# A change to a kernel

A Trainium2 kernel in raw Bass. Each change is traced through the code before it is run; then its result is given, and at the end why.

## The inputs

From the reference program:

~~~python
D_MODEL = 1024
BATCH = 1
SEQ = 512
DEPTH = 2
N_MEM = 256
N_EVEN = (DEPTH + 1) // 2
N_ODD = DEPTH // 2
ALPHA = (2.0 * DEPTH) ** 0.25
BETA = (8.0 * DEPTH) ** -0.25
LN_EPS = 1e-5
NEG = -1e30
POOL_WIDTH = D_MODEL // 2
POOL_WINDOWS = (2, 4, 8, 16)
POOL_GROUP = POOL_WIDTH // len(POOL_WINDOWS)
NSA_HEADS = 8
NSA_KV_HEADS = 2
NSA_HEAD_DIM = (D_MODEL // 2) // NSA_HEADS
NSA_GROUP = NSA_HEADS // NSA_KV_HEADS
CMP_BLOCK = 32
CMP_STRIDE = 16
SEL_BLOCK = 64
SEL_COUNT = 16
WINDOW = 512
Q_BLOCK = 128
N_BRANCH = 3
FORCE_SCORE = 1e4
ROPE_THETA = 500000.0
ROT_DIM = NSA_HEAD_DIM // 4
Q_WIDTH = NSA_HEADS * NSA_HEAD_DIM
KV_WIDTH = NSA_KV_HEADS * NSA_HEAD_DIM
GATE_WIDTH = NSA_HEADS * N_BRANCH
EVEN_SPLITS = (POOL_WIDTH, Q_WIDTH, GATE_WIDTH) + (KV_WIDTH,) * (2 * N_BRANCH)
EVEN_IN_WIDTH = sum(EVEN_SPLITS)
RNN_WIDTH = 1280
RNN_BLOCKS = 10
RNN_BLOCK_W = RNN_WIDTH // RNN_BLOCKS
CONV_WIDTH = 4
LRU_C = 8.0
X_HEADS = 4
X_HEAD_DIM = D_MODEL // X_HEADS
~~~

The reference program's inputs, by name, type and shape:

~~~text
x: float32 [1, 512, 1024]
mem: float32 [1, 256, 1024]
positions: int32 [1, 512]
e_w_in: float32 [1, 1024, 1816]
e_pool_w: float32 [1, 4, 128, 128]
e_pool_scale: float32 [1, 512]
e_cmp_pos_k: float32 [1, 32, 64]
e_cmp_pos_v: float32 [1, 32, 64]
e_cmp_wk: float32 [1, 2048, 64]
e_cmp_wv: float32 [1, 2048, 64]
e_w_out: float32 [1, 1024, 1024]
o_w_in: float32 [1, 1024, 2560]
o_conv_w: float32 [1, 4, 1280]
o_conv_b: float32 [1, 1280]
o_wa: float32 [1, 10, 128, 128]
o_ba: float32 [1, 1280]
o_wx: float32 [1, 10, 128, 128]
o_bx: float32 [1, 1280]
o_lambda: float32 [1, 1280]
o_w_out: float32 [1, 1280, 1024]
x_wq: float32 [2, 1024, 1024]
x_wkv: float32 [2, 1024, 2048]
x_wo: float32 [2, 1024, 1024]
f_w_up: float32 [2, 1024, 5632]
f_w_down: float32 [2, 2816, 1024]
ln_g: float32 [2, 3, 1024]
ln_b: float32 [2, 3, 1024]
~~~

## The kernel

This version passes the check below. Parts that the changes do not touch are left out, as marked.

~~~python
from contextlib import ExitStack
import numpy as np
import concourse.bass as bass
from concourse import mybir
F32 = mybir.dt.float32
F32R = mybir.dt.float32r
BF16 = mybir.dt.bfloat16
I32 = mybir.dt.int32
ALU = mybir.AluOpType
ACT = mybir.ActivationFunctionType
AX = mybir.AxisListType
P = 128
D = 1024
KT = D // P
SEQ = 512
TT = SEQ // P
MEM = 256
MT = MEM // P
# ... lines 19 to 23 left out
HEADS, KV_HEADS, HD = 8, 2, 64
GROUP = HEADS // KV_HEADS
GATES = HEADS * 3
CMP_BLOCK, CMP_STRIDE = 32, 16
NCMP = (SEQ - CMP_BLOCK) // CMP_STRIDE + 1
ROT = HD // 4
HALF = ROT // 2
RNN = 1280
RT = RNN // P
X_HEADS, X_HD = 4, D // 4
FFN = 2816
FT = FFN // P
PAD = 16
CONV = 4
COLS = 512
BANK = 512
# ... lines 40 to 49 left out
V_POSK, V_POSV = 0, CMP_BLOCK
# ... lines 51 to 61 left out
def shape_constants():
# ... lines 63 to 66 left out
    for g, w in enumerate(WINDOWS):
        c[:, C_PINV + g * PAD:C_PINV + (g + 1) * PAD] = 1.0 / np.minimum(np.arange(PAD) + 1, w)
    c[:, C_INVF:C_INVF + HALF] = np.float32(500000.0) ** (-np.arange(HALF, dtype=np.float32) * np.float32(2.0) / np.float32(ROT))
# ... lines 70 to 72 left out
        c[:, C_CMASK + t * 32:C_CMASK + (t + 1) * 32] = np.where(ends[None, :] <= tok[:, None], 0.0, NEG)
        c[:, C_ROWOK + t] = tok >= CMP_BLOCK - 1
    row = np.arange(P)
    c[:, C_SEL:C_SEL + KT] = row[:, None] % KT == np.arange(KT)
    c[:, C_LOW] = row // KT % 2
    c[:, C_LOW + 1] = 1 - 2 * c[:, C_LOW]
    return c
# ... lines 80 to 86 stand in the diff
    for l in range(DEPTH):
        if l:
            g += [("oin0", KT, 4, 0), ("oin1", KT, 4, 0), ("ra0", 0, 4, 0), ("ia0", 0, 4, 0)]
            g += [("oin2", KT, 4, 0), ("ra1", 0, 4, 0), ("ia1", 0, 4, 0)]
            g += [("oin3", KT, 4, 0), ("ra2", 0, 4, 0), ("oin4", KT, 4, 0)]
            g += [("oout0", RT, 0, 4), ("oout1", RT, 0, 4)]
        g += [(f"ln{l}0_0", 0, 4, 4), (f"ln{l}0_1", 0, 4, 4)]
        g += [(f"q{l}_0", KT, 4, 0), (f"q{l}_1", KT, 4, 0), (f"xattn{l}", 0, 0, 0)]
        g += [(f"xo{l}_0", 0, 4, 4), (f"xo{l}_1", 0, 4, 4)]
        g += [(f"wo{l}_0", KT, 0, 4), (f"wo{l}_1", KT, 0, 4)]
        if l == 0:
            g += [("k1_0", KT, 4, 0), ("k1_1", KT, 4, 0)]
        g += [(f"ln{l}1_0", 0, 4, 4), (f"ln{l}1_1", 0, 4, 4)]
        g += [(f"up{l}_{n}", KT, 2, 2) for n in range(FT // 2)]
        g += [(f"dn{l}_0", FT, 0, 4), (f"dn{l}_1", FT, 0, 4)]
        if l == 0:
            g += [("v1_0", KT, 2, 0), ("v1_1", KT, 2, 0)]
            g += [("ln02_0", 0, 4, 4), ("ln02_1", 0, 4, 4)]
    return g
PLAN = plan_groups()
INDEX = {name: i for i, (name, _, _, _) in enumerate(PLAN)}
CHUNK0 = {name: sum(k for _, k, _, _ in PLAN[:i]) for name, i in INDEX.items()}
ACT_BEFORE = {name: sum(a for _, _, a, _ in PLAN[:i]) for name, i in INDEX.items()}
# ... lines 110 to 116 left out
BRANCHES = ("sel", "win", "cmp")
UNIT_HEADS = [8, 4, 2, 2]
UNITS = [u for qb in range(TT) for u in
# ... lines 120 to 124 left out
def unit_blocks(u):
    qb, b, _, heads = UNITS[u]
    return [(kb, r) for kb in range(1 if b == "cmp" else qb + 1) for r in range(heads)]
PT_BEFORE = [sum((len(unit_blocks(v)) + 3) // 4 for v in range(u)) for u in range(len(UNITS) + 1)]
def hybrid_trunk(nc, a, out):
    ctx = ExitStack()
    with ctx:
        def at(name, shape, dt, offset):
            return nc.alloc_sbuf_tensor_at(name, shape, dt, offset=offset)
# ... lines 134 to 146 left out
        v_mem, o_v = place("v_mem", [P, MT, D], F32)
# ... lines 148 to 157 left out
        weight, _ = place("weight", [P, 2, HEADS], F32)
        gates, _ = place("gates", [P, TT, GATES], F32)
        kcT, _ = place("kcT", [P, KV_HEADS, NCMP], F32)
        vc_tok, _ = place("vc_tok", [NCMP, KV_HEADS * HD], F32)
        trig, _ = place("trig", [P, 2, TT + 1, HALF], F32)
        lru_c, _ = place("lru_c", [P, 2, RT], F32)
        bias_sel, _ = place("bias_sel", [2 * KT, KT], F32R)
        ln_g, o_ln = place("ln_g", [P, D], F32)
        ln_b, _ = place("ln_b", [P, D], F32)
        bias_raw, _ = place("bias_raw", [2 * KT, P], F32)
        bias_hi, _ = place("bias_hi", [2 * KT, P], F32R)
        bias_rows, _ = place("bias_rows", [2 * KT, P], F32R)
        cur[0] = o_ln + 10 * 2 * P * 4
        m0 = cur[0]
        mem_hi, _ = place("mem_hi", [P, KT, MEM], F32R)
        mem_lo, _ = place("mem_lo", [P, KT, MEM], F32R)
        G = cur[0]
# ... lines 175 to 199 stand in the diff
        rows_ps = at("rows_ps", [4, P], F32, G + 9216)
        rows_rg = at("rows_rg", [V_END - V_CONVW, P], F32, G + 9728)
        pos_i = at("pos_i", [P, TT + 1], I32, G + 16384)
        pos_f = at("pos_f", [P, TT + 1], F32, G + 16416)
        ang = at("ang", [P, 4, (TT + 1) * HALF], F32, G + 16448)
        q_x = at("q_x", [P, KT, SEQ], F32, G)
        px = at("px", [P, 2, X_HEADS, MEM], F32, G + 16384)
        pxT = at("pxT", [P, MT, X_HEADS, SEQ], F32, G + 24576)
        silu = at("silu", [P, 2, SEQ], F32, o_v)
        gf = at("gf", [P, 2, SEQ], F32, o_v + 4096)
# ... lines 210 to 226 left out
        ps = ctx.enter_context(nc.psum_tensor("ps", [P, 8, BANK], F32))
        def sem(name):
            return ctx.enter_context(nc.semaphore(name))
        w_landed = [sem(f"w_landed{i}") for i in range(RING)]
        s_x = [sem(f"s_x{t}") for t in range(TT)]
        s_consts, s_mem, s_rows, s_pos = sem("s_consts"), sem("s_mem"), sem("s_rows"), sem("s_pos")
        s_cmpw, s_poolw, s_lnp, s_wgates, s_posb = sem("s_cmpw"), sem("s_poolw"), sem("s_lnp"), sem("s_wgates"), sem("s_posb")
        s_out = sem("s_out")
        w_rounded, w_split, w_used = sem("w_rounded"), sem("w_split"), sem("w_used")
        filled = sem("filled")
        evac_a, evac_d = sem("evac_a"), sem("evac_d")
        a_chain, d_chain = sem("a_chain"), sem("d_chain")
# ... lines 239 to 244 stand in the diff
        x_scored, x_maxed, x_exped, x_scaled = sem("x_scored"), sem("x_maxed"), sem("x_exped"), sem("x_scaled")
        x_turned, xpt_d, xpt_a = sem("x_turned"), sem("xpt_d"), sem("xpt_a")
        ln_var, ln_sd, ln_coef, x_ready = sem("ln_var"), sem("ln_sd"), sem("ln_coef"), sem("x_ready")
        tile_turned, x_whole, x_whole_pool = sem("tile_turned"), sem("x_whole"), sem("x_whole_pool")
        bias_ready = sem("bias_ready")
        g_hi_ready, g_ready = sem("g_hi_ready"), sem("g_ready")
        conv_ready, ta_ready, m2_ready, mult_ready, h_ready = sem("conv_ready"), sem("ta_ready"), sem("m2_ready"), sem("mult_ready"), sem("h_ready")
        y_full, y_hi_ready, y_ready = sem("y_full"), sem("y_hi_ready"), sem("y_ready")
        sp_ready, sp_exp, lru_ready, pads_ready, keep_ready = sem("sp_ready"), sem("sp_exp"), sem("lru_ready"), sem("pads_ready"), sem("keep_ready")
# ... lines 254 to 300 left out
        def _(sp):
# ... lines 302 to 345 left out
            sp.wait_ge(filled, TURNED["ra2"])
# ... lines 347 to 362 left out
        def _(pool):
            for half in (0, 1):
                pool.dma_start(rows_posk[:, half, :], a["e_cmp_pos_k"][0]).then_inc(s_rows, 16)
                pool.dma_start(rows_posv[:, half, :], a["e_cmp_pos_v"][0]).then_inc(s_rows, 16)
# ... lines 367 to 371 left out
            for c in range(len(CHUNKS)):
                s, n = c % RING, WIDTH[c]
                pool.wait_ge(w_rounded, c + 1)
                nc.gpsimd.tensor_tensor(w_lo[:, s, :n], w_raw[:, s, :n], w_hi[:, s, :n].bitcast(F32),
                                        ALU.subtract).then_inc(w_split, 1)
# ... lines 377 to 380 left out
        def group_filled(eng, name):
            if PLAN[INDEX[name]][1]:
                eng.wait_ge(w_used, CHUNK0[name] + PLAN[INDEX[name]][1])
            else:
                eng.wait_ge(filled, TURNED[name])
        def probs_of(u, r):
            n = unit_width(u)
# ... lines 388 to 393 stand in the diff
        def quarter(p):
            return p.rearrange("p (k s) -> p k s", s=P)
        @block.tensor
        def _(pe):
            def begin(name):
                i = INDEX[name]
                if i >= 2:
                    before = PLAN[i - 2][0]
                    evacuated(before)
                return 4 * (i % 2)
            def evacuated(name):
                if ACT_AFTER[name]:
                    pe.wait_ge(evac_a, ACT_AFTER[name])
                if DVE_AFTER[name]:
                    pe.wait_ge(evac_d, DVE_AFTER[name])
            def passes(outp, k, steps, w, x, w_first):
                for n, (i, j) in enumerate(((0, 0), (0, 1), (1, 0))):
# ... lines 411 to 414 left out
            def turn(out_, in_, n=P):
                return nc.tensor.transpose(out_, in_, ident[0:n, 0:n])
            def turn_tokens(name, tok, tiles):
                b0 = begin(name)
# ... lines 419 to 421 left out
                last.then_inc(filled, 1)
            fm = (fm_hi, fm_lo)
            mem = (mem_hi, mem_lo)
            def product(name, act, tokens, feature_major, col0=(0, P, 2 * P, 3 * P), ready=None, order=None):
                b0, steps = begin(name), PLAN[INDEX[name]][1]
# ... lines 427 to 450 left out
            b0 = begin("small")
            pe.wait_ge(s_rows, 16 * 10)
            turn(ps[:, b0, V_POSK:V_POSK + CMP_BLOCK], rows_posk[:, :, :].rearrange("l a d -> l (a d)"), CMP_BLOCK)
            turn(ps[:, b0, V_POSV:V_POSV + CMP_BLOCK], rows_posv[:, :, :].rearrange("l a d -> l (a d)"), CMP_BLOCK)
            turn(ps[:, b0, V_PSCALE:V_PSCALE + 4], rows_ps[:, :], 4)
            turn(ps[:, b0, V_CONVW:V_END], rows_rg[:, :], V_END - V_CONVW).then_inc(filled, 1)
# ... lines 457 to 460 left out
            product("ein1", fm, SEQ, False)
            product("ein2", fm, SEQ, False)
            product("ein3", fm, SEQ, True, (0, GATES, GATES + P))
            product("k0_0", mem, MEM, True)
            b0 = begin("mix")
            pe.wait_ge(s_poolw, 16)
            pe.wait_ge(pooled_ready, 4)
# ... lines 468 to 479 stand in the diff
                for g in range(KV_HEADS):
                    for t in range(TT):
                        last = turn(ps[:, b0 + 2 * b + g, t * P:(t + 1) * P],
                                    kdup[:, b, t, g, :, :].rearrange("p a d -> p (a d)"))
            last.then_inc(filled, 1)
            b0 = begin("cmp")
            pe.wait_ge(rawpos_ready, 4)
            pe.wait_ge(s_cmpw, 64)
            for n in (0, 1):
                for g in range(KV_HEADS):
                    half = slice(g * HD, (g + 1) * HD)
                    for l in range(CMP_BLOCK):
                        src = raw_pos[half, n, l // CMP_STRIDE, l:l + (NCMP - 1) * CMP_STRIDE + 1:CMP_STRIDE]
                        nc.tensor.matmul(ps[0:NCMP, b0 + g, n * HD:(n + 1) * HD], src, cmp_w[half, n, l, :],
                                         start=(l == 0), stop=(l == CMP_BLOCK - 1))
            for t in range(TT):
                last = turn(ps[:, b0 + 2, t * GATES:(t + 1) * GATES], gateT[:, t * P:(t + 1) * P], GATES)
            last.then_inc(filled, 1)
            product("k0_1", mem, MEM, True)
            b0 = begin("tkc")
            pe.wait_ge(kcdup_ready, 1)
            for g in range(KV_HEADS):
                last = turn(ps[:, b0 + g, 0:NCMP], kc_dup[:, g, :, :].rearrange("p a d -> p (a d)"), NCMP)
            last.then_inc(filled, 1)
            evacuated("tkc")
            pe.wait_ge(tables_ready, 3)
            def scores(u):
                qb, b, h0, heads = UNITS[u]
                b0 = 2 * (u % 2)
                if b == "cmp":
                    for i in (0, 1):
                        nc.tensor.matmul(ps[:, b0 + i, 0:P].rearrange("p (r n) -> p r n", n=32)[:, :, 0:NCMP], ident_b[:, :],
# ... lines 512 to 527 stand in the diff
            def turn_probs(u):
                qb, b, h0, heads = UNITS[u]
                pe.wait_ge(exped, u + 1)
                blocks = unit_blocks(u)
                n = NCMP if b == "cmp" else P
                for j in range(0, len(blocks), 4):
                    i = PT_BEFORE[u] + j // 4
                    if i >= 2:
                        pe.wait_ge(pt_d, i - 1)
                    for jj, (kb, r) in enumerate(blocks[j:j + 4]):
                        p = probs_of(u, r)[:, kb * P:kb * P + n]
                        last = nc.tensor.matmul(ps[0:n, 4 + i % 2, jj * P:(jj + 1) * P], p, ident, start=True, stop=True,
                                                is_transpose=True if n == P else None)
                    last.then_inc(turned, 1)
            def weigh(u):
                qb, b, h0, heads = UNITS[u]
# ... lines 544 to 547 left out
                for r in range(heads):
                    g = (h0 + r) // GROUP
                    mine = [(i, kb) for i, (kb, rr) in enumerate(blocks) if rr == r]
                    for i, kb in mine:
                        if b == "cmp":
                            p, v = probsT[0:NCMP, u % 2, i, :], vc_tok[:, g * HD:(g + 1) * HD]
                        else:
                            c0 = 256 * BRANCHES.index(b) + P + g * HD
# ... lines 556 to 567 left out
            b0 = 4 * (INDEX["to"] % 2)
# ... lines 569 to 571 left out
            last.then_inc(filled, 1)
# ... lines 573 to 576 left out
            for l in range(DEPTH):
                if l:
                    def recurrence_gates(n):
# ... lines 580 to 582 left out
                        for i, kind in enumerate(("ra", "ia")):
                            b0 = begin(f"{kind}{n}") if (n, i) != (2, 1) else b0 + tiles
# ... lines 585 to 587 left out
                            if (n, i) != (2, 0):
                                last.then_inc(filled, 1)
# ... lines 590 to 600 left out
                def turn_normed(i):
                    v = 3 * l + i
                    pe.wait_ge(bias_ready, v + 1)
                    for t in range(TT):
                        if t % 2 == 0:
                            b0 = begin(f"ln{l}{i}_{t // 2}")
                        pe.wait_ge(x_ready, TT * v + t + 1)
                        for half in (0, 1):
                            dst = ps[:, b0 + 2 * (t % 2) + half, :]
                            for kk in range(4):
                                k = 4 * half + kk
                                nc.tensor.matmul(dst[:, kk * P:(kk + 1) * P], x_res[:, t, k * P:(k + 1) * P], ident,
                                                 start=(kk == 0), stop=False, is_transpose=True, skip_group_check=True)
                            last = nc.tensor.matmul(dst.rearrange("p (k s) -> p k s", s=P), bias_rows[:, :],
                                                    bias_sel[:, 4 * half:4 * half + 4].unsqueeze(2).to_broadcast([2 * KT, 4, P]),
                                                    start=False, stop=True, skip_group_check=True)
                        last.then_inc(tile_turned, 1)
                    evacuated(f"ln{l}{i}_1")
# ... lines 619 to 628 stand in the diff
                def x_scores_again(u):
                    pe.wait_ge(x_exped, l * TT + u - 1)
                    x_scores(u, range(X_HEADS)).then_inc(x_scored, 1)
                def x_turn(u):
                    pe.wait_ge(x_scaled, l * TT + u + 1)
                    if u >= 2:
# ... lines 635 to 641 stand in the diff
                    pe.wait_ge(xpt_a, l * TT + u + 1)
                def x_weigh(b0, j, r, t0, t1):
                    for m in range(MT):
                        c0 = r * X_HD + (j % 2) * P
                        last = nc.tensor.matmul(ps[:, b0 + j, t0 * P:t1 * P], v_mem[:, m, c0:c0 + P], pxT[:, m, r, t0 * P:t1 * P],
                                                start=(m == 0), stop=(m == MT - 1))
                    return last
                evacuated(f"q{l}_0")
                x_scores(0, (0, 1))
                x_scores(1, (0, 1))
                evacuated(f"q{l}_1")
                x_scores(0, (2, 3)).then_inc(x_scored, 1)
                x_scores(1, (2, 3)).then_inc(x_scored, 1)
                x_scores_again(2)
                x_turn(0)
                x_scores_again(3)
                x_turn(1)
# ... lines 659 to 674 stand in the diff
                if l == 0:
                    product("k1_0", mem, MEM, True)
                    product("k1_1", mem, MEM, True)
                turn_normed(1)
                for n in range(FT // 2):
                    product(f"up{l}_{n}", fm, SEQ, True)
                product(f"dn{l}_0", (g_hi, g_lo), SEQ, False, ready=lambda k: pe.wait_ge(g_ready, l * FT + k + 1))
                product(f"dn{l}_1", (g_hi, g_lo), SEQ, False)
                if l == 0:
                    product("v1_0", mem, MEM, False)
                    product("v1_1", mem, MEM, False)
                    turn_normed(2)
        @block.scalar
        def _(act):
# ... lines 689 to 694 left out
            def round_weights(last):
                for c in range(rounded[0], min(last, len(CHUNKS))):
# ... lines 697 to 700 left out
                    nc.scalar.activation(w_hi[:, s, :n], w_raw[:, s, :n], ACT.Copy).then_inc(w_rounded, 1)
# ... lines 702 to 705 left out
            def filled_by(name):
                round_weights(CHUNK0[name] + PLAN[INDEX[name]][1] + RING - 1)
                group_filled(act, name)
# ... lines 709 to 712 left out
            def copy_turned(name, hi, j):
                nc.scalar.activation(fm_target(hi, name, j), quarter(bank(name, j)), ACT.Copy).then_inc(evac_a, 1)
            def keys_evac(l, n):
                filled_by(f"k{l}_{n}")
                for j in range(4):
                    nc.scalar.activation(k_mem[:, 4 * n + j, :], bank(f"k{l}_{n}", j)[:, :MEM], ACT.Copy).then_inc(evac_a, 1)
            for name in ("x0", "x1"):
                group_filled(act, name)
                for j in range(4):
                    copy_turned(name, fm_hi, j)
            filled_by("small")
            nc.scalar.activation(chan[:, :], bank("small", 0)[:, 0:V_END], ACT.Copy).then_inc(evac_a, 1)
# ... lines 725 to 727 left out
            act.wait_ge(sp_ready, 1)
            nc.scalar.activation(lru_c[:, 1, :], lru_c[:, 0, :], ACT.Exp).then_inc(sp_exp, 1)
            act.wait_ge(pads_ready, 1)
            filled_by("ein0")
            for j in range(4):
                nc.scalar.activation(pool_in[:, j, PAD:], bank("ein0", j), ACT.Copy).then_inc(evac_a, 1)
# ... lines 734 to 743 stand in the diff
                nc.scalar.activation(raw_cmp[:, n, :], bank("ein3", 1 + n), ACT.Copy).then_inc(evac_a, 1)
            keys_evac(0, 0)
            filled_by("mix")
# ... lines 747 to 758 stand in the diff
            nc.scalar.activation(kc_tok[:, :, :], cmp_banks[:, :, 0:HD], ACT.Copy).then_inc(evac_a, 1)
            nc.scalar.activation(vc_tok[:, :].rearrange("n (g d) -> n g d", d=HD), cmp_banks[:, :, HD:2 * HD], ACT.Copy).then_inc(evac_a, 1)
            nc.scalar.activation(gates[:, :, :].rearrange("p t c -> p (t c)"), bank("cmp", 2)[:, 0:TT * GATES], ACT.Copy).then_inc(evac_a, 1)
            keys_evac(0, 1)
            filled_by("tkc")
            for g in range(KV_HEADS):
                nc.scalar.activation(kcT[:, g, :], bank("tkc", g)[:, 0:NCMP], ACT.Copy).then_inc(evac_a, 1)
            def exps(u):
                qb, b, h0, heads = UNITS[u]
                act.wait_ge(maxed, u + 1)
                for r in range(heads):
                    hh = h0 + r
                    n, c0 = NCMP if b == "cmp" else (qb + 1) * P, r // 2 * unit_width(u)
                    last = nc.scalar.activation(probs_of(u, r)[:, :n], ps[:, 2 * (u % 2) + hh % 2, c0:c0 + n], ACT.Exp,
# ... lines 773 to 779 left out
            for t in range(TT):
                nc.scalar.activation(fm_hi[:, 4:8, t * P:(t + 1) * P], quarter(bank("to", t)), ACT.Copy).then_inc(evac_a, 1)
            def values_evac(l):
                for n in (0, 1):
                    filled_by(f"v{l}_{n}")
                    for m in range(MT):
                        nc.scalar.activation(v_mem[:, m, 512 * n:512 * (n + 1)], bank(f"v{l}_{n}", m), ACT.Copy).then_inc(evac_a, 1)
            def norm(l, i, spread):
# ... lines 788 to 793 left out
                for t in range(TT):
# ... lines 795 to 799 left out
                    nc.scalar.activation(x_res[:, t, :], x_res[:, t, :], ACT.Copy, scale=lnc[:, 2, t:t + 1]).then_inc(x_ready, 1)
# ... lines 801 to 809 left out
            for l in range(DEPTH):
                if l:
                    def gelus(n):
                        first, tiles, name = GATE_SETS[n]
                        filled_by(name)
                        for j in range(tiles):
                            nc.scalar.activation(gelu[:, first + j, :], bank(name, j), ACT.Gelu_apprx_tanh).then_inc(evac_a, 1)
                    def y_rounded(n, meanwhile):
                        first, tiles, _ = GATE_SETS[n]
                        for j in range(tiles):
                            i = sum(s[1] for s in GATE_SETS[:n]) + j
                            act.wait_ge(y_full, i + 1)
                            nc.scalar.activation(y_hi[:, first + j, :], h[:, first + j, :], ACT.Copy).then_inc(y_hi_ready, 1)
# ... lines 823 to 826 left out
                    def x_evac(n):
# ... lines 828 to 832 left out
                        for j in range(tiles):
                            nc.scalar.activation(x_pad[:, n % 2, j, CONV - 1:], bank(name, b + j), ACT.Copy).then_inc(evac_a, 1)
                    def decays(n, meanwhile):
# ... lines 836 to 849 left out
                        act.wait_ge(evac_a, ACT_BEFORE[f"ra{n}"] + tiles)
# ... lines 851 to 857 left out
                        for j in range(tiles):
                            nc.scalar.activation(RA[n][:, j, :], RA[n][:, j, :], ACT.Exp,
                                                 scale=lru_c[:, 1, first + j:first + j + 1]).then_inc(ta_ready, 1)
# ... lines 861 to 885 left out
                for n in (0, 1):
                    filled_by(f"q{l}_{n}")
                    for j in range(4):
                        nc.scalar.activation(q_x[:, 4 * n + j, :], bank(f"q{l}_{n}", j), ACT.Copy, scale=X_HD ** -0.5).then_inc(evac_a, 1)
                def x_exps(u):
                    v = l * TT + u
                    act.wait_ge(x_maxed, v + 1)
                    if u >= 2:
# ... lines 894 to 905 stand in the diff
                x_exps(2)
                x_copy(1)
                x_exps(3)
                x_copy(2)
                x_copy(3)
                for n in (0, 1):
                    filled_by(f"xo{l}_{n}")
                    for j in range(4):
                        nc.scalar.activation(fm_hi[:, 4 * n + j, :], bank(f"xo{l}_{n}", j), ACT.Copy).then_inc(evac_a, 1)
# ... lines 915 to 919 left out
                for n in range(FT // 2):
                    name = f"up{l}_{n}"
                    filled_by(name)
                    for j in (0, 1):
                        if n:
                            act.wait_ge(evac_d, DVE_BEFORE[name] - 1 + j)
                        nc.scalar.activation(silu[:, j, :], bank(name, j), ACT.Silu).then_inc(evac_a, 1)
                    for j in (0, 1):
                        i = l * FT + 2 * n + j
                        act.wait_ge(evac_d, DVE_BEFORE[name] + j + 1)
                        nc.scalar.activation(g_hi[:, 2 * n + j, :], gf[:, j, :], ACT.Copy).then_inc(g_hi_ready, 1)
# ... lines 931 to 935 left out
        def _(dve):
# ... lines 937 to 941 left out
            def low_part(lo, full, hi, done):
                nc.vector.tensor_tensor(lo, full, hi.bitcast(F32), ALU.subtract).then_inc(done, 1)
            def turn_evac(name, hi, lo):
                for j in range(4):
                    dve.wait_ge(evac_a, ACT_BEFORE[name] + j + 1)
# ... lines 947 to 954 left out
            nc.vector.memset(pool_in[:, :, 0:PAD], 0.0).then_inc(pads_ready, 1)
# ... lines 956 to 1000 left out
            for g, win in enumerate(WINDOWS):
                dve.wait_ge(evac_a, ACT_BEFORE["ein0"] + g + 1)
# ... lines 1003 to 1008 left out
                settle(nc.vector.tensor_tensor(src[:, PAD:2 * PAD], src[:, PAD:2 * PAD],
                                               consts[:, C_PINV + g * PAD:C_PINV + (g + 1) * PAD], ALU.mult))
                settle(nc.vector.tensor_tensor(u[:, PAD:2 * PAD], src[:, PAD:2 * PAD], u[:, PAD:2 * PAD], ALU.subtract))
                nc.vector.scalar_tensor_tensor(out=u[:, 2 * PAD:], in0=src[:, 2 * PAD:], scalar=1.0 / win, in1=u[:, 2 * PAD:],
                                               op0=ALU.mult, op1=ALU.subtract).then_inc(pooled_ready, 1)
                dve.wait_ge(pooled_ready, g + 1)
            def rotate(x1, x2, cos, sin, tmp, done=None):
                t0, t1, t2 = tmp
                nc.vector.tensor_tensor(t0, x1, sin, ALU.mult)
                nc.vector.tensor_tensor(t1, x2, sin, ALU.mult)
                settle(nc.vector.tensor_tensor(t2, x1, cos, ALU.mult))
                settle(nc.vector.tensor_tensor(x2, x2, cos, ALU.mult))
                nc.vector.tensor_tensor(x1, t2, t1, ALU.subtract)
                last = nc.vector.tensor_tensor(x2, x2, t0, ALU.add)
                if done is None:
                    settle(last)
                else:
                    last.then_inc(done, 1)
# ... lines 1027 to 1036 stand in the diff
                    kh = kv_tok[:, t, 256 * b:256 * b + P].rearrange("p (g d) -> p g d", d=HD)
                    tmp = [rot_tmp[:, i, (b * TT + t) * 16:(b * TT + t + 1) * 16].rearrange("p (g d) -> p g d", d=HALF) for i in range(3)]
                    cs = [trig[:, i, t, :].unsqueeze(1).to_broadcast([P, KV_HEADS, HALF]) for i in (0, 1)]
                    rotate(kh[:, :, 0:HALF], kh[:, :, HALF:ROT], cs[0], cs[1], tmp)
                for t in range(TT):
                    src = kv_tok[:, t, 256 * b:256 * b + P].rearrange("p (g d) -> p g d", d=HD)
# ... lines 1043 to 1048 stand in the diff
                    c0 = (V_POSK, V_POSV)[n] + part * CMP_STRIDE
                    nc.vector.tensor_tensor(raw_pos[:, n, part, :].rearrange("p (b l) -> p b l", l=CMP_STRIDE),
                                            raw_cmp[:, n, :].rearrange("p (b l) -> p b l", l=CMP_STRIDE),
                                            chan[:, c0:c0 + CMP_STRIDE].unsqueeze(1).to_broadcast([P, SEQ // CMP_STRIDE, CMP_STRIDE]),
                                            ALU.add).then_inc(rawpos_ready, 1)
            for j in range(4):
# ... lines 1055 to 1063 stand in the diff
            nc.vector.tensor_copy(kc_dup[:, :, 1, :], kc).then_inc(kcdup_ready, 1)
            def row_max(u):
                qb, b, h0, heads = UNITS[u]
                dve.wait_ge(scored, u + 1)
                w, n = unit_width(u), NCMP if b == "cmp" else (qb + 1) * P
                s = ps[:, 2 * (u % 2):2 * (u % 2) + 2, 0:heads // 2 * w].rearrange("p i (r n) -> p i r n", n=w)[:, :, :, 0:n]
                m = negmax[:, u % 2, 0:heads].rearrange("p (r i) -> p i r", i=2)
                nc.vector.tensor_reduce(m, s, AX.X, ALU.max, negate=True).then_inc(maxed, 1)
            dve.wait_ge(evac_a, ACT_AFTER["cmp"])
# ... lines 1073 to 1075 left out
            for u, (qb, b, h0, heads) in enumerate(UNITS):
                n = NCMP if b == "cmp" else P
                blocks = unit_blocks(u)
                for j in range(0, len(blocks), 4):
                    i, m = PT_BEFORE[u] + j // 4, min(4, len(blocks) - j)
                    dve.wait_ge(turned, i + 1)
                    nc.vector.tensor_copy(probsT[0:n, u % 2, j:j + m, :].rearrange("p b q -> p (b q)"),
                                          ps[0:n, 4 + i % 2, 0:m * P]).then_inc(pt_d, 1)
# ... lines 1084 to 1096 left out
                if b == "cmp":
                    nc.vector.tensor_tensor(dst.rearrange("p (r d) -> p r d", d=HD), o, wb, ALU.mult).then_inc(o_evac, 1)
                    dve.wait_ge(o_evac, u + 1)
                else:
                    nc.vector.tensor_tensor(o_tmp[:, 0:heads * HD].rearrange("p (r d) -> p r d", d=HD), o, wb, ALU.mult).then_inc(o_evac, 1)
                    dve.wait_ge(o_evac, u + 1)
                    added += 1
                    nc.vector.tensor_tensor(dst, dst, o_tmp[:, 0:heads * HD], ALU.add).then_inc(o_ready, 1)
                    dve.wait_ge(o_ready, added)
            for t in range(TT):
                dve.wait_ge(evac_a, ACT_BEFORE["to"] + t + 1)
                low_part(fm_lo[:, 4:8, t * P:(t + 1) * P], quarter(bank("to", t)), fm_hi[:, 4:8, t * P:(t + 1) * P], evac_d)
            def add_residual(n, name, t):
# ... lines 1110 to 1112 left out
                nc.vector.scalar_tensor_tensor(out=xs, in0=xs, scalar=ALPHA, in1=bank(name, t), op0=ALU.mult,
                                               op1=ALU.add).then_inc(evac_d, 1)
            def half_stats(n, name, t):
                dve.wait_ge(evac_d, DVE_BEFORE[name] + t + 1)
# ... lines 1117 to 1156 left out
            for l in range(DEPTH):
                if l == 0:
                    norm(0, 0, ("eout0", "eout1"))
                if l:
# ... lines 1161 to 1164 left out
                    def conv(n):
                        first, tiles, name, b = RG_SETS[n]
                        for j in range(tiles):
                            dve.wait_ge(evac_a, ACT_BEFORE[name] + b + j + 1)
# ... lines 1169 to 1201 left out
                    def y_tile(n, j):
                        first, _, name = GATE_SETS[n]
                        dve.wait_ge(evac_a, ACT_BEFORE[name] + j + 1)
# ... lines 1205 to 1227 left out
                    recurrence(2)
                    for j in range(5):
                        if j < 4:
                            y_tile(2, j)
                        if j:
                            y_low(2, j - 1)
# ... lines 1234 to 1240 stand in the diff
                    wt = weight[:, u % 2, 0:X_HEADS]
                    settle(nc.vector.reciprocal(wt, rowsum[:, u % 2, 0:X_HEADS]))
                    nc.vector.tensor_tensor(px[:, u % 2, :, :], px[:, u % 2, :, :], wt.unsqueeze(2).to_broadcast([P, X_HEADS, MEM]),
# ... lines 1244 to 1250 stand in the diff
                x_scale(1)
                x_max(2)
                x_copy(0)
                x_scale(2)
                x_max(3)
                x_copy(1)
# ... lines 1257 to 1259 left out
                for n in (0, 1):
                    name = f"xo{l}_{n}"
                    for j in range(4):
                        dve.wait_ge(evac_a, ACT_BEFORE[name] + j + 1)
                        low_part(fm_lo[:, 4 * n + j, :], bank(name, j), fm_hi[:, 4 * n + j, :], evac_d)
                norm(l, 1, (f"wo{l}_0", f"wo{l}_1"))
                for n in range(FT // 2):
                    name = f"up{l}_{n}"
                    group_filled(dve, name)
                    for j in (0, 1):
                        i = l * FT + 2 * n + j
                        dve.wait_ge(evac_a, ACT_BEFORE[name] + j + 1)
# ... lines 1272 to 1274 left out
                        nc.vector.tensor_tensor(gf[:, j, :], silu[:, j, :], bank(name, 2 + j), ALU.mult).then_inc(evac_d, 1)
# ... lines 1276 to 1296 left out
~~~

## The check

Each version is built for the chip and then run in the instruction-level simulator with its race detector on. The run must end, and the outputs must be finite and agree with the reference within bounds. A version can fail by a data race, a semaphore race, a deadlock, NaN or inf, wrong values, a read of memory that it has not written, or a refusal by the build. The simulator fills memory that was never written with NaN and refuses most reads of bytes that still belong to an earlier tile.

## Change 1, to the kernel above

~~~diff
--- before.py
+++ after.py
@@ -80,7 +80,7 @@
 def plan_groups():
     g = [("x0", 0, 4, 4), ("x1", 0, 4, 4), ("small", 0, 1, 0)]
     g += [("ein0", KT, 4, 0), ("tm", 0, 4, 4), ("ein1", KT, 4, 0), ("ein2", KT, 4, 0), ("ein3", KT, 3, 0)]
-    g += [("k0_0", KT, 4, 0), ("mix", 0, 4, 4), ("tq", 0, 4, 0), ("tk", 0, 4, 0), ("cmp", 0, 3, 0), ("k0_1", KT, 4, 0), ("tkc", 0, 2, 0)]
+    g += [("k0_0", KT, 4, 0), ("mix", 0, 4, 4), ("tq0", 0, 2, 2), ("tq1", 0, 2, 2), ("tk", 0, 4, 4), ("cmp", 0, 3, 0), ("k0_1", KT, 4, 0), ("tkc", 0, 2, 0)]
     g += [("attn", 0, 0, 0), ("to", 0, 4, 4)]
     g += [("eout0", KT, 0, 4), ("eout1", KT, 0, 4)]
     g += [("v0_0", KT, 2, 0), ("v0_1", KT, 2, 0)]
@@ -175,25 +175,27 @@
         g_hi = at("g_hi", [P, FT, SEQ], F32R, G)
         g_lo = at("g_lo", [P, FT, SEQ], F32R, G + FT * SEQ * 4)
         assert G + 2 * FT * SEQ * 4 <= 229344, G + 2 * FT * SEQ * 4
-        q_tok = at("q_tok", [P, TT, 512], F32, G)
-        kv_tok = at("kv_tok", [P, TT, 512], F32, G + 8192)
-        qT = at("qT", [P, TT, SEQ], F32, G + 16384)
-        kT = at("kT", [P, 2, KV_HEADS, SEQ], F32, G + 24576)
-        kdup = at("kdup", [P, 2, TT, KV_HEADS, 2, HD], F32, G + 32768)
-        probs = at("probs", [P, 2, 2 * SEQ], F32, G + 40960)
-        raw_cmp = at("raw_cmp", [P, 2, SEQ], F32, G + 40960)
-        raw_pos = at("raw_pos", [P, 2, 2, SEQ], F32, G + 45056)
-        kc_tok = at("kc_tok", [NCMP, KV_HEADS, HD], F32, G)
-        kc_dup = at("kc_dup", [NCMP, KV_HEADS, 2, HD], F32, G + 512)
-        rot_tmp = at("rot_tmp", [P, 3, TT * HEADS * HALF], F32, G + 53248)
-        probsT = at("probsT", [P, 2, 2 * TT, P], F32, G + 57344)
-        o_tok = at("o_tok", [P, TT, 512], F32, G + 65536)
-        pool_in = at("pool_in", [P, 4, PAD + SEQ], F32, G + 57344)
-        pool_sum = at("pool_sum", [P, 2, PAD + SEQ], F32, G + 65792)
-        gateT = at("gateT", [GATES, SEQ], F32, G + 70016)
+        q_tok = at("q_tok", [P, TT, HEADS, 2, HD], F32R, G)
+        o_tok = at("o_tok", [P, TT, 512], F32, G)
+        o_tmp = at("o_tmp", [P, HEADS * HD], F32, G + 8192)
+        kc_tok = at("kc_tok", [NCMP, KV_HEADS, HD], F32, G + 12288)
+        kc_dup = at("kc_dup", [NCMP, KV_HEADS, 2, HD], F32, G + 12800)
+        kc_tmp = at("kc_tmp", [NCMP, 3, KV_HEADS * HALF], F32, G + 13824)
+        kv_tok = at("kv_tok", [P, TT, 512], F32, G + 16384)
+        qT = at("qT", [P, HEADS, SEQ], F32R, G + 24576)
+        pool_w = at("pool_w", [P, 4, P], F32, G + 24576)
+        kT_hi = at("kT_hi", [P, 2, KV_HEADS, SEQ], F32R, G + 40960)
+        kT_lo = at("kT_lo", [P, 2, KV_HEADS, SEQ], F32R, G + 49152)
+        pool_in = at("pool_in", [P, 4, PAD + SEQ], F32, G + 40960)
+        pool_sum = at("pool_sum", [P, 2, PAD + SEQ], F32, G + 49408)
+        rot_tmp = at("rot_tmp", [P, 3, TT * HEADS * HALF], F32, G + 53632)
+        kdup = at("kdup", [P, 2, TT, KV_HEADS, 2, HD], F32, G + 57344)
+        probs = at("probs", [P, 2, 2 * SEQ], F32, G + 57344)
+        raw_pos = at("raw_pos", [P, 2, 2, SEQ], F32, G + 65536)
+        probsT = at("probsT", [P, 2, 2 * TT, P], F32, G + 65536)
         cmp_w = at("cmp_w", [P, 2, CMP_BLOCK, HD], F32, G + 73728)
-        o_tmp = at("o_tmp", [P, HEADS * HD], F32, G + 73728)
-        pool_w = at("pool_w", [P, 4, P], F32, G + 24576)
+        gateT = at("gateT", [GATES, SEQ], F32, o_v)
+        raw_cmp = at("raw_cmp", [P, 2, SEQ], F32, o_v + 2048)
         mem_tok = at("mem_tok", [P, MT, D], F32, G)
         rows_posk = at("rows_posk", [CMP_BLOCK, 2, HD], F32, G + 8192)
         rows_posv = at("rows_posv", [CMP_BLOCK, 2, HD], F32, G + 8704)
@@ -239,6 +241,7 @@
         tables_ready, cols_ready = sem("tables_ready"), sem("cols_ready")
         ang_ready, trig_ready = sem("ang_ready"), sem("trig_ready")
         pooled_ready, q_ready, kdup_ready, rawpos_ready = sem("pooled_ready"), sem("q_ready"), sem("kdup_ready"), sem("rawpos_ready")
+        q_rotated, q_hi_ready = sem("q_rotated"), sem("q_hi_ready")
         kcdup_ready = sem("kcdup_ready")
         scored, maxed, exped = sem("scored"), sem("maxed"), sem("exped")
         turned, pt_d, summed, pv_done, o_evac, o_ready = sem("turned"), sem("pt_d"), sem("summed"), sem("pv_done"), sem("o_evac"), sem("o_ready")
@@ -388,6 +391,8 @@
             return probs[:, u % 2, r * n:(r + 1) * n]
         def bank(name, j):
             return ps[:, 4 * (INDEX[name] % 2) + j, :]
+        def x_halves(l):
+            return 4 * (INDEX[f"q{l}_0"] % 2), 4 * (INDEX[f"q{l}_1"] % 2)
         def fm_target(tile_hi, name, j):
             t, k = 2 * int(name[-1] if name != "tm" else 0) + j // 2, 4 * (j % 2)
             return tile_hi[:, k:k + 4, t * P:(t + 1) * P]
@@ -468,12 +473,14 @@
             for g in range(4):
                 last = nc.tensor.matmul(ps[:, b0 + g, :], pool_w[:, g, :], pool_in[:, g, PAD:], start=True, stop=True)
             last.then_inc(filled, 1)
-            b0 = begin("tq")
             pe.wait_ge(q_ready, 1)
-            for j in range(4):
-                for t in range(TT):
-                    last = turn(ps[:, b0 + j, t * P:(t + 1) * P], q_tok[:, t, j * P:(j + 1) * P])
-            last.then_inc(filled, 1)
+            for n in (0, 1):
+                b0 = begin(f"tq{n}")
+                for j in range(4):
+                    for t in range(TT):
+                        hh = 4 * n + j
+                        last = turn(ps[:, b0 + j, t * P:(t + 1) * P], q_tok[:, t, hh, :, :].rearrange("p i d -> p (i d)").bitcast(F32))
+                last.then_inc(filled, 1)
             b0 = begin("tk")
             pe.wait_ge(kdup_ready, 2)
             for b in (0, 1):
@@ -512,16 +519,17 @@
                                          cmask_b[:, qb, 0:NCMP].unsqueeze(1).to_broadcast([P, HEADS // 2, NCMP]),
                                          start=True, stop=False, skip_group_check=True)
                 for hh in range(h0, h0 + heads):
-                    half = slice((hh % 2) * HD, (hh % 2 + 1) * HD)
                     c0 = (hh - h0) // 2 * unit_width(u)
-                    q, g, bank_ = qT[half, hh // 2, qb * P:(qb + 1) * P], hh // GROUP, b0 + hh % 2
+                    q, g, bank_ = qT[:, hh, qb * P:(qb + 1) * P], hh // GROUP, b0 + hh % 2
                     if b == "cmp":
-                        last = nc.tensor.matmul(ps[:, bank_, c0:c0 + NCMP], q, kcT[half, g, :], start=False, stop=True,
+                        last = nc.tensor.matmul(ps[:, bank_, c0:c0 + NCMP], q.bitcast(F32), kcT[:, g, :], start=False, stop=True,
                                                 skip_group_check=True)
                     else:
                         n = (qb + 1) * P
-                        nc.tensor.matmul(ps[:, bank_, c0:c0 + n], q, kT[half, BRANCHES.index(b), g, :n], start=True, stop=False,
-                                         skip_group_check=True)
+                        m = max(n, 2 * P) if c0 + 2 * P <= BANK else n
+                        for i, k_ in enumerate((kT_hi, kT_lo)):
+                            nc.tensor.matmul(ps[:, bank_, c0:c0 + m], q, k_[:, BRANCHES.index(b), g, :m], start=(i == 0),
+                                             stop=False, skip_group_check=True)
                         last = nc.tensor.matmul(ps[:, bank_, c0 + qb * P:c0 + n], ident_b[:, :], causal_b[:, :], start=False,
                                                 stop=True, skip_group_check=True)
                 last.then_inc(scored, 1)
@@ -619,10 +627,11 @@
                 turn_normed(0)
                 product(f"q{l}_0", fm, SEQ, True)
                 product(f"q{l}_1", fm, SEQ, True)
+                sb, tb = x_halves(l)
                 def x_scores(u, heads):
                     for r in heads:
                         for k in (0, 1):
-                            last = nc.tensor.matmul(ps[:, 4 + 2 * (u % 2) + r // 2, (r % 2) * MEM:(r % 2 + 1) * MEM],
+                            last = nc.tensor.matmul(ps[:, sb + 2 * (u % 2) + r // 2, (r % 2) * MEM:(r % 2 + 1) * MEM],
                                                     q_x[:, 2 * r + k, u * P:(u + 1) * P], k_mem[:, 2 * r + k, :],
                                                     start=(k == 0), stop=(k == 1))
                     return last
@@ -635,7 +644,7 @@
                         copied(u - 2)
                     for m in range(MT):
                         for r in range(X_HEADS):
-                            last = turn(ps[:, 2 * (u % 2) + m, r * P:(r + 1) * P], px[:, u % 2, r, m * P:(m + 1) * P])
+                            last = turn(ps[:, tb + 2 * (u % 2) + m, r * P:(r + 1) * P], px[:, u % 2, r, m * P:(m + 1) * P])
                         last.then_inc(x_turned, 1)
                 def copied(u):
                     pe.wait_ge(xpt_d, l * TT + u + 1)
@@ -659,16 +668,16 @@
                 x_turn(2)
                 copied(TT - 2)
                 for j in (0, 1):
-                    x_weigh(0, j, 0, 0, TT - 1)
+                    x_weigh(tb, j, 0, 0, TT - 1)
                 x_turn(TT - 1)
                 copied(TT - 1)
                 for j in (0, 1):
-                    x_weigh(0, j, 0, TT - 1, TT)
+                    x_weigh(tb, j, 0, TT - 1, TT)
                 for j in (2, 3):
-                    last = x_weigh(0, j, 1, 0, TT)
+                    last = x_weigh(tb, j, 1, 0, TT)
                 last.then_inc(filled, 1)
                 for j in range(4):
-                    last = x_weigh(4, j, 2 + j // 2, 0, TT)
+                    last = x_weigh(sb, j, 2 + j // 2, 0, TT)
                 last.then_inc(filled, 1)
                 product(f"wo{l}_0", fm, SEQ, False, ready=lambda k: evacuated(f"xo{l}_{k // 4}") if k % 4 == 0 else None)
                 product(f"wo{l}_1", fm, SEQ, False)
@@ -734,10 +743,13 @@
             turn_evac("tm", mem_hi)
             filled_by("ein1")
             for j in range(4):
-                nc.scalar.activation(q_tok[:, j, :], bank("ein1", j), ACT.Copy, scale=HD ** -0.5).then_inc(evac_a, 1)
+                nc.scalar.activation(q_tok[:, j, :, 1, :].bitcast(F32), bank("ein1", j).rearrange("p (h d) -> p h d", d=HD), ACT.Copy, scale=HD ** -0.5).then_inc(evac_a, 1)
             filled_by("ein2")
             for j in range(4):
                 nc.scalar.activation(kv_tok[:, j, :], bank("ein2", j), ACT.Copy).then_inc(evac_a, 1)
+            for t in range(TT):
+                act.wait_ge(q_rotated, t + 1)
+                nc.scalar.activation(q_tok[:, t, :, 0, :], q_tok[:, t, :, 1, :].bitcast(F32), ACT.Copy).then_inc(q_hi_ready, 1)
             filled_by("ein3")
             nc.scalar.activation(gateT[:, :], bank("ein3", 0)[0:GATES, :], ACT.Sigmoid).then_inc(evac_a, 1)
             for n in (0, 1):
@@ -747,12 +759,13 @@
             for j in range(4):
                 nc.scalar.activation(fm_hi[:, j, :], bank("mix", j), ACT.Copy,
                                      scale=chan[:, V_PSCALE + j:V_PSCALE + j + 1]).then_inc(evac_a, 1)
-            filled_by("tq")
-            for j in range(4):
-                nc.scalar.activation(qT[:, j, :], bank("tq", j), ACT.Copy).then_inc(evac_a, 1)
+            for n in (0, 1):
+                filled_by(f"tq{n}")
+                for j in (0, 1):
+                    nc.scalar.activation(qT[:, 4 * n + j, :], bank(f"tq{n}", j), ACT.Copy).then_inc(evac_a, 1)
             filled_by("tk")
             for j in range(4):
-                nc.scalar.activation(kT[:, j // 2, j % 2, :], bank("tk", j), ACT.Copy).then_inc(evac_a, 1)
+                nc.scalar.activation(kT_hi[:, j // 2, j % 2, :], bank("tk", j), ACT.Copy).then_inc(evac_a, 1)
             filled_by("cmp")
             b0 = 4 * (INDEX["cmp"] % 2)
             cmp_banks = ps[0:NCMP, b0:b0 + 2, :]
@@ -894,12 +907,12 @@
                         act.wait_ge(x_turned, MT * (v - 1))
                     for r in range(X_HEADS):
                         c0 = (r % 2) * MEM
-                        last = nc.scalar.activation(px[:, u % 2, r, :], ps[:, 4 + 2 * (u % 2) + r // 2, c0:c0 + MEM], ACT.Exp,
+                        last = nc.scalar.activation(px[:, u % 2, r, :], ps[:, x_halves(l)[0] + 2 * (u % 2) + r // 2, c0:c0 + MEM], ACT.Exp,
                                                     bias=negmax[:, u % 2, r:r + 1], accum_out=rowsum[:, u % 2, r:r + 1])
                     last.then_inc(x_exped, 1)
                 def x_copy(u):
                     act.wait_ge(x_turned, MT * (l * TT + u) + 2)
-                    nc.scalar.activation(pxT[:, 1, :, u * P:(u + 1) * P], quarter(ps[:, 2 * (u % 2) + 1, :]), ACT.Copy).then_inc(xpt_a, 1)
+                    nc.scalar.activation(pxT[:, 1, :, u * P:(u + 1) * P], quarter(ps[:, x_halves(l)[1] + 2 * (u % 2) + 1, :]), ACT.Copy).then_inc(xpt_a, 1)
                 x_exps(0)
                 x_exps(1)
                 x_copy(0)
@@ -1027,10 +1040,10 @@
             dve.wait_ge(trig_ready, 2)
             dve.wait_ge(evac_a, ACT_AFTER["ein1"])
             for t in range(TT):
-                qh = q_tok[:, t, :].rearrange("p (h d) -> p h d", d=HD)
+                qh = q_tok[:, t, :, 1, :].bitcast(F32)
                 tmp = [rot_tmp[:, i, t * 64:(t + 1) * 64].rearrange("p (h d) -> p h d", d=HALF) for i in range(3)]
                 cs = [trig[:, i, t, :].unsqueeze(1).to_broadcast([P, HEADS, HALF]) for i in (0, 1)]
-                rotate(qh[:, :, 0:HALF], qh[:, :, HALF:ROT], cs[0], cs[1], tmp, None if t < TT - 1 else q_ready)
+                rotate(qh[:, :, 0:HALF], qh[:, :, HALF:ROT], cs[0], cs[1], tmp, q_rotated)
             dve.wait_ge(evac_a, ACT_AFTER["ein2"])
             for b in (0, 1):
                 for t in range(TT):
@@ -1043,6 +1056,11 @@
                     last = nc.vector.tensor_copy(kdup[:, b, t, :, 0, :], src)
                     last = nc.vector.tensor_copy(kdup[:, b, t, :, 1, :], src)
                 last.then_inc(kdup_ready, 1)
+            for t in range(TT):
+                dve.wait_ge(q_hi_ready, t + 1)
+                last = nc.vector.tensor_tensor(q_tok[:, t, :, 1, :], q_tok[:, t, :, 1, :].bitcast(F32),
+                                               q_tok[:, t, :, 0, :].bitcast(F32), ALU.subtract)
+            last.then_inc(q_ready, 1)
             for n in (0, 1):
                 dve.wait_ge(evac_a, ACT_BEFORE["ein3"] + 2 + n)
                 for part in (0, 1):
@@ -1055,9 +1073,16 @@
                 dve.wait_ge(evac_a, ACT_BEFORE["mix"] + j + 1)
                 nc.vector.scalar_tensor_tensor(out=fm_lo[:, j, :], in0=bank("mix", j), scalar=chan[:, V_PSCALE + j:V_PSCALE + j + 1],
                                                in1=fm_hi[:, j, :].bitcast(F32), op0=ALU.mult, op1=ALU.subtract).then_inc(evac_d, 1)
+            for n in (0, 1):
+                group_filled(dve, f"tq{n}")
+                for j in (2, 3):
+                    nc.vector.tensor_copy(qT[:, 4 * n + j, :], bank(f"tq{n}", j)).then_inc(evac_d, 1)
+            for j in range(4):
+                dve.wait_ge(evac_a, ACT_BEFORE["tk"] + j + 1)
+                low_part(kT_lo[:, j // 2, j % 2, :], bank("tk", j), kT_hi[:, j // 2, j % 2, :], evac_d)
             dve.wait_ge(evac_a, ACT_BEFORE["cmp"] + 1)
             kc = kc_tok[:, :, :]
-            tmp = [rot_tmp[0:NCMP, i, 128:144].rearrange("p (g d) -> p g d", d=HALF) for i in range(3)]
+            tmp = [kc_tmp[:, i, :].rearrange("p (g d) -> p g d", d=HALF) for i in range(3)]
             cs = [trig[0:NCMP, i, TT, :].unsqueeze(1).to_broadcast([NCMP, KV_HEADS, HALF]) for i in (0, 1)]
             rotate(kc[:, :, 0:HALF], kc[:, :, HALF:ROT], cs[0], cs[1], tmp)
             nc.vector.tensor_copy(kc_dup[:, :, 0, :], kc)
@@ -1234,7 +1259,8 @@
                     norm(1, 0, ("oout0", "oout1"))
                 def x_max(u):
                     dve.wait_ge(x_scored, l * TT + u + 1)
-                    s = ps[:, 4 + 2 * (u % 2):6 + 2 * (u % 2), :].rearrange("p b (h m) -> p (b h) m", m=MEM)
+                    b0 = x_halves(l)[0] + 2 * (u % 2)
+                    s = ps[:, b0:b0 + 2, :].rearrange("p b (h m) -> p (b h) m", m=MEM)
                     nc.vector.tensor_reduce(negmax[:, u % 2, 0:X_HEADS], s, AX.X, ALU.max, negate=True).then_inc(x_maxed, 1)
                 def x_scale(u):
                     dve.wait_ge(x_exped, l * TT + u + 1)
@@ -1244,7 +1270,7 @@
                                             ALU.mult).then_inc(x_scaled, 1)
                 def x_copy(u):
                     dve.wait_ge(x_turned, MT * (l * TT + u) + 1)
-                    nc.vector.tensor_copy(pxT[:, 0, :, u * P:(u + 1) * P], quarter(ps[:, 2 * (u % 2), :])).then_inc(xpt_d, 1)
+                    nc.vector.tensor_copy(pxT[:, 0, :, u * P:(u + 1) * P], quarter(ps[:, x_halves(l)[1] + 2 * (u % 2), :])).then_inc(xpt_d, 1)
                 x_max(0)
                 x_max(1)
                 x_scale(0)
~~~

### Trace

1. Hunks in order.
   - PLAN: `tq` becomes `tq0`, `tq1` (2 ACT + 2 DVE evacuations each), and `tk` gains 4 DVE evacuations.
   - Layout at G: nearly all attention tiles move. `q_tok`, `qT`, `kT_hi`, `kT_lo` become F32R, `kc_tmp` is new, and `gateT` and `raw_cmp` move to `o_v`.
   - New semaphores: `q_rotated`, `q_hi_ready`.
   - New `x_halves`: replaces literal banks 4 and 0 in cross attention on PE, ACT and DVE.
   - PE: two tq groups, and scores over 128 contraction rows with hi and lo keys and widened `m`.
   - ACT: q goes to slot 1, the rounded copy to slot 0; evacuations are split.
   - DVE: rotation signals `q_rotated`; a low part of q, half of the qT copies, and `kT_lo` are added.

2. Indices. x0 0, x1 1, small 2, ein0 3, tm 4, ein1 5, ein2 6, ein3 7, k0_0 8, mix 9, tq0 10, tq1 11, tk 12, cmp 13, k0_1 14, tkc 15, attn 16, to 17, eout0 18. Every group from `tk` on flips its bank half. q0_0 is 24 and q0_1 25. With 11 up groups and the layer-1 entries, q1_0 is 66 and q1_1 67. So `x_halves` gives (0, 4) in both layers; the old indices were odd, matching the literal 4. xo_0 is q_0 + 3, in the other half, which is `tb`; xo_1 is `sb`. PE writes, ACT and DVE reads, and `bank("xo..")` all agree.

3. Does the flip break the fixed attention banks? Scores use 0-3 and turned probabilities 4-5. k0_1 now holds 0-3 and tkc 4-7. `evacuated("tkc")` waits on the running `evac_a`, and ACT evacuates k0_1 before tkc on a strict FIFO, so both halves are free. eout0 now takes banks 0-3. Its last score readers are the exps, and every `turn_probs(u)` waited for `exped`; it also consumes the output of `to`. `to` takes 4-7 with its own `b0 = 4 * (INDEX["to"] % 2)`. Banks 4-5 were read by DVE under `pt_d`. The wait for `o_ready` and the banks of `weigh` are in left-out lines; a wait for the final `o_ready` follows every DVE read of the weighed banks, but the printed lines do not show it.

4. Evacuation counts. `evac_a`: tq0 2 (j 0, 1), tq1 2, tk 4. `evac_d` in DVE order: mix 4, tq0 2 (j 2, 3), tq1 2, tk 4 by `low_part`. These equal PLAN. For tq, ACT reads group banks 0, 1 and DVE 2, 3. For tk, DVE waits `ACT_BEFORE["tk"] + j + 1`, so ACT is past bank j. No two engines share a bank at once. The Trainium skill's PSUM page warns that even two readers of a bank and quadrant collide; this split avoids it.

5. Can the new handshake lock up? ACT evacuates ein1 and ein2, then waits `q_rotated` 1..4. DVE rotates after `ACT_AFTER["ein1"]` and trig, which earlier ACT work supplies: the printed run from tm to tkc holds no sine. DVE then turns k after ein2, which ACT evacuated before its wait, writes kdup, and waits `q_hi_ready` 1..4, which ACT can now give. The last subtract raises `q_ready` to 1. PE waits for it after mix. tq1 needs mix evacuated by DVE: that comes after the raw-position adds, which need only ein3. tk needs tq0's two DVE copies. Every edge points backward, so no cycle appears.

6. Rotation without `settle` between q tiles: is a temporary reused too soon? Tile t uses columns t*64..t*64+63, disjoint. The k tiles reuse 0..127 (q tiles 0 and 1), and the settles inside q tiles 2 and 3 follow the last reads of those. Tile 3's columns 192..255 are next overwritten by `kT_lo`, after many settled k operations. ACT's read of slot 1 is behind `q_rotated`, on the final op of the rotation, the same final signal that `q_ready` carried before; the low subtraction waits for ACT, which itself waited for the tile.

7. Bytes relative to G:
   - q_tok 0-16384
   - kv_tok 16384-24576
   - qT 24576-40960
   - kT_hi 40960-49152, kT_lo 49152-57344
   - pool_in 40960-49408, pool_sum to 53632, rot_tmp to 56704
   - kdup and probs 57344-65536
   - raw_pos and probsT 65536-73728
   - cmp_w 73728-90112, as before

   The coexisting tiles do not intersect.

8. Aliases over time. q_tok covers `mem_tok` and the row tiles, all read by PE in small and tm before ein1 fills. kv_tok covers `pos_i`, `pos_f` and `ang`; ACT writes it after ein2, after its own sines on the same queue, and the sines follow DVE's range work through `ang_ready` (those lines are left out). qT covers `pool_w`, last read in mix, and tq0 fills later. kT_hi covers pool_in, also last read in mix. kT_lo covers pool_sum and rot_tmp, DVE's own earlier tiles. kc_tok, kc_dup and kc_tmp (12288-14016) lie in q_tok but are written after cmp fills, after the tq transposes. o_tok (0-8192) and o_tmp (8192-10240) miss them. probs follows kdup through scored and maxed; probsT follows raw_pos through turned. gateT and raw_cmp (0-6144 of the 8192-byte v_mem) are consumed before v0 is evacuated.

9. Score mathematics. A transposed q head has hi on rows 0-63 and lo on 64-127. kdup and kc_dup repeat the key on both halves, so 128 rows give (hi + lo)·k; two passes add k_hi and k_lo. The cmp branch bitcasts q to F32 against full `kcT[:, g, :]`, of matching height.

10. Does the widened `m` damage a neighbour? In qb 0, n = 128 and c0 takes 0, 128, 256, 384; m is 256, 256, 256, 128. Head 0 writes 0-255 and finishes with its causal term on 0-127. The next head of that bank begins with `start` at 128, clears the bits and overwrites 128-383, erasing the spill. The last writes 384-511. The skill says `first_mm` clears bits, not data, so finished heads remain. qb 1: n = 256 with c0 0 and 256, no spill; qb 2 and 3: c0 = 0. Keys 128-255 read by qb 0 are already written, since k0_1's `begin` waited for tk on both counters.

11. Legality. qT is written as F32R by ACT and DVE, kT_lo by a subtract into F32R like `fm_lo`; all matmuls keep to one bank of 512 columns. The F32 writes to slot 1 are bitcast, and the F32R subtract rewrites it before the transposes, which read as F32. Operands are SBUF or PSUM on engines able to reach them.

12. Weighing. The riskiest new access is the 256-wide score write into a neighbour's columns; `start=(i == 0)` on the next head closes it. Less certain are the left-out waits of `to` under the flipped half and any unseen literal bank. No printed line yields a fault, so a pass is forecast.

Verdict before the run: it passes the check (chance of passing: 82 in 100).

### Result

The version passed the check.

## Why change 1 passed

A near version read memory that it had not written, or went out of bounds:

~~~text
RuntimeError: Attempt to read data for sbuf tensor q_tok_83 (id: 40) accessed memory that's potentially conflicting with
  - q_tok_hi_84 (line 133, 
~~~

From that version to this one (the hunks that bear on the fault; 2 others are left out):

~~~diff
--- before.py
+++ after.py
@@ -176,6 +176,5 @@
         g_lo = at("g_lo", [P, FT, SEQ], F32R, G + FT * SEQ * 4)
         assert G + 2 * FT * SEQ * 4 <= 229344, G + 2 * FT * SEQ * 4
-        q_tok = at("q_tok", [P, TT, HEADS, 2, HD], F32, G)
-        q_tok_hi = at("q_tok_hi", [P, TT, HEADS, 2, HD], F32R, G)
+        q_tok = at("q_tok", [P, TT, HEADS, 2, HD], F32R, G)
         o_tok = at("o_tok", [P, TT, 512], F32, G)
         o_tmp = at("o_tmp", [P, HEADS * HD], F32, G + 8192)
@@ -481,5 +480,5 @@
                     for t in range(TT):
                         hh = 4 * n + j
-                        last = turn(ps[:, b0 + j, t * P:(t + 1) * P], q_tok[:, t, hh, :, :].rearrange("p i d -> p (i d)"))
+                        last = turn(ps[:, b0 + j, t * P:(t + 1) * P], q_tok[:, t, hh, :, :].rearrange("p i d -> p (i d)").bitcast(F32))
                 last.then_inc(filled, 1)
             b0 = begin("tk")
@@ -751,5 +750,5 @@
             for t in range(TT):
                 act.wait_ge(q_rotated, t + 1)
-                nc.scalar.activation(q_tok_hi[:, t, :, 0, :], q_tok[:, t, :, 1, :], ACT.Copy).then_inc(q_hi_ready, 1)
+                nc.scalar.activation(q_tok[:, t, :, 0, :], q_tok[:, t, :, 1, :].bitcast(F32), ACT.Copy).then_inc(q_hi_ready, 1)
             filled_by("ein3")
             nc.scalar.activation(gateT[:, :], bank("ein3", 0)[0:GATES, :], ACT.Sigmoid).then_inc(evac_a, 1)
@@ -1060,5 +1059,6 @@
             for t in range(TT):
                 dve.wait_ge(q_hi_ready, t + 1)
-                last = nc.vector.tensor_tensor(q_tok[:, t, :, 1, :], q_tok[:, t, :, 1, :], q_tok[:, t, :, 0, :], ALU.subtract)
+                last = nc.vector.tensor_tensor(q_tok[:, t, :, 1, :], q_tok[:, t, :, 1, :].bitcast(F32),
+                                               q_tok[:, t, :, 0, :].bitcast(F32), ALU.subtract)
             last.then_inc(q_ready, 1)
             for n in (0, 1):
~~~

The place most easily broken is `q_tok`, which holds two precisions: ACT writes a rounded copy into slot 0, DVE replaces slot 1 with the low part, and PE transposes both slots together. The passing version has one allocation, `q_tok = at("q_tok", [P, TT, HEADS, 2, HD], F32R, G)`, and changes the type at each F32 use with `.bitcast(F32)`. Every byte is therefore written and read under one name.

The near version put a second tensor, `q_tok_hi`, at the same offset `G`. ACT wrote slot 0 as `q_tok_hi[:, t, :, 0, :]`, and the DVE subtract then read `q_tok[:, t, :, 0, :]`. The message names just that clash: a read of `q_tok_83` touching memory "potentially conflicting with" `q_tok_hi_84`. The failing instruction is not named. The subtract is likely, since it is the first read of slot 0 that the semaphores allow; the transpose of both slots, which waits for `q_ready`, would read the same mixture.

The rule comes from the message: the simulator refuses most reads under one tensor's name of bytes that another tensor at that address holds. It is not a stated chip rule. The engine order was already there: `q_rotated`, then `q_hi_ready`, then `q_ready`.

The other risk, the 256-column score writes in `qb` 0, holds because the next head in the bank begins with `start=(i == 0)` and overwrites the spill.

The trace in hindsight. The forecast was right. Steps 5, 6 and 10 carry the pass: the handshake has no cycle, the temporaries are disjoint or reused behind settles, and the score spill is overwritten. Step 11 saw the bitcasts on `q_tok` but treated them as operand legality, never testing the ownership of bytes by tensor name that the near version broke.

Step 8 is false in "kT_hi covers pool_in": `pool_in` ends at 49408 and `kT_hi` at 49152, so the last 256 bytes lie in `kT_lo`. Mix still reads them first.

Steps 3 and 8 rested on left-out lines for the banks and waits of `weigh` and `to` and for the sines. The pass removes those doubts for the simulator's run; a chip run is not run.

To carry over. When a change keeps two precisions in one SBUF buffer, check that each read uses the tensor name under which the bytes were last written; one allocation with `.bitcast` at the uses keeps that true, a second `at` over the same bytes does not ensure it.
